# A change to a kernel

A Trainium2 kernel in Tile for eight cores. Each change is traced through the code before it is run; then its result is given, and at the end why.

## The inputs

From the reference program:

~~~python
D_MODEL = 1024
BATCH = 1
SEQ = 2048
DEPTH = 1
D_MIX = D_MODEL
S5_WIDTH = D_MIX // 4
S5_GROUP = 16
S5_GROUPS = S5_WIDTH // S5_GROUP
S5_STATE = 64
S5_MIN_DECAY = 1e-4
GLA_WIDTH = D_MIX // 2
GLA_HEADS = 4
GLA_DV = GLA_WIDTH // GLA_HEADS
GLA_DK = GLA_DV // 2
GLA_KEY_WIDTH = GLA_HEADS * GLA_DK
GLA_GATE_RANK = 16
GLA_TAU = 16.0
GLA_CHUNK = 64
LRU_WIDTH = D_MIX - S5_WIDTH - GLA_WIDTH
LRU_BLOCKS = 8
LRU_BLOCK = LRU_WIDTH // LRU_BLOCKS
LRU_CONV = 4
LRU_C = 8.0
D_FF = 4 * D_MODEL
DEEPNORM_ALPHA = (2 * DEPTH) ** 0.25
DEEPNORM_BETA = (8 * DEPTH) ** -0.25
LN_EPS = 1e-5
RMS_EPS = 1e-6
SPLIT_SIZES = (S5_WIDTH, GLA_KEY_WIDTH, GLA_KEY_WIDTH, GLA_WIDTH, GLA_WIDTH,
               GLA_GATE_RANK, LRU_WIDTH, LRU_WIDTH)
D_IN = sum(SPLIT_SIZES)
kernel_name = 'hymba_style_s5_gla_rglru_deepnorm'
_first_inputs = setup_float32
_narrow_inputs = setup_float32
~~~

The reference program's inputs, by name, type and shape, before any split over the cores:

~~~text
x: bfloat16 [1, 2048, 1024]
ln_in_g: bfloat16 [1024]
ln_in_b: bfloat16 [1024]
w_in: bfloat16 [1, 1024, 2320]
s5_lambda_re: bfloat16 [1, 16, 64]
s5_lambda_im: bfloat16 [1, 16, 64]
s5_log_dt: bfloat16 [1, 16]
s5_b_re: bfloat16 [1, 16, 64, 16]
s5_b_im: bfloat16 [1, 16, 64, 16]
s5_c_re: bfloat16 [1, 16, 16, 64]
s5_c_im: bfloat16 [1, 16, 16, 64]
s5_d: bfloat16 [1, 256]
s5_w_glu: bfloat16 [1, 256, 256]
gla_w_gate_up: bfloat16 [1, 16, 256]
gla_b_gate: bfloat16 [1, 256]
gla_norm_g: bfloat16 [1, 128]
lru_conv_w: bfloat16 [1, 4, 256]
lru_conv_b: bfloat16 [1, 256]
lru_w_r: bfloat16 [1, 8, 32, 32]
lru_b_r: bfloat16 [1, 256]
lru_w_i: bfloat16 [1, 8, 32, 32]
lru_b_i: bfloat16 [1, 256]
lru_lambda: bfloat16 [1, 256]
w_out: bfloat16 [1, 1024, 1024]
ln1_g: bfloat16 [1, 1024]
ln1_b: bfloat16 [1, 1024]
mlp_w1: bfloat16 [1, 1024, 4096]
mlp_w2: bfloat16 [1, 4096, 1024]
ln2_g: bfloat16 [1, 1024]
ln2_b: bfloat16 [1, 1024]
~~~

## The kernel

This version passes the check below. Parts that the changes do not touch are left out, as marked.

~~~python
import math
from contextlib import ExitStack
import numpy as np
import concourse.bass as bass
import concourse.tile as tile
from concourse import mybir
from concourse.masks import make_identity
from concourse.replica_groups import get_cc_xor_peer_info
F32 = mybir.dt.float32
BF16 = mybir.dt.bfloat16
ALU = mybir.AluOpType
ACTF = mybir.ActivationFunctionType
ENG = mybir.EngineType
AXX = mybir.AxisListType.X
ALPHA = 2.0 ** 0.25
LN_EPS = 1e-5
RMS_EPS = 1e-6
MAGIC = 12582912.0
TWO_PI = 6.283185
GROUP = [list(range(8))]
AX = ("core_a", "core_b", "hbm")
def input_shard_spec():
    return {
        "s5_lambda_re": (None, AX, None),
        "s5_lambda_im": (None, AX, None),
        "s5_log_dt": (None, AX),
        "s5_b_re": (None, AX, None, None),
        "s5_b_im": (None, AX, None, None),
        "s5_c_re": (None, AX, None, None),
        "s5_c_im": (None, AX, None, None),
        "s5_d": (None, AX),
    }
def _pid_table():
    t = np.zeros((8, 32), np.float32)
    for p in range(8):
        for q in range(8):
            on = q < p
            t[p, 8 + q] = 1.0 if on else 0.0
            t[p, 16 + q] = 0.0 if on else 1.0
        t[p, 24] = 1.0 if p > 0 else 0.0
    return t
def _const_row():
    k9 = np.array([3, 2, 1, 0, 0, 1, 2, 3, 4], np.float32)
    n64 = 4.0 * np.arange(64, dtype=np.float32)
    e7 = 256.0 * np.arange(6, -1, -1, dtype=np.float32)
    return np.concatenate([k9, n64, e7])[None, :].astype(np.float32).copy()
def kernel(tc: tile.TileContext, ins: dict, outs: list) -> None:
    nc = tc.nc
    out = outs[0]
    V, A, G, T = nc.vector, nc.scalar, nc.gpsimd, nc.tensor
    act = A.activation
    pid = nc.sync.partition_id()
# ... lines 53 to 55 left out
    with ExitStack() as es:
        W = es.enter_context(tc.sbuf_pool(name="wts", bufs=1))
        psp = es.enter_context(tc.psum_pool(name="ps", bufs=1))
        P = es.enter_context(tc.sbuf_pool(name="persist", bufs=1))
        bst = ExitStack()
        S = bst.enter_context(tc.sbuf_pool(name="stageB", bufs=1))
        es.enter_context(tc.manual_schedule(engines={ENG.PE, ENG.Activation, ENG.DVE, ENG.SP, ENG.Pool}))
        def ps(shape, name, dt=F32):
            return psp.tile(shape, dt, name=name, tag="ps", bufs=5)
        def lps(shape, name, dt=F32):
            return psp.tile(shape, dt, name=name, tag="lp", bufs=3)
        def t1(shape, name, dt=BF16):
            return S.tile(shape, dt, name=name, tag="t1", bufs=10)
        def t2(shape, name, dt=F32):
            return S.tile(shape, dt, name=name, tag="t2", bufs=14)
        def t4(shape, name, dt=F32):
            return S.tile(shape, dt, name=name, tag="t4", bufs=4)
        win = S.tile([128, 8, 2320], BF16, name="win")
        wv = ins["w_in"][0].rearrange("(k p) c -> p k c", p=128)
        def ldw(c0, c1):
            nc.sync.dma_start(out=win[:, :, c0:c1], in_=wv[:, :, c0:c1])
        x_own = t4([128, 2, 1024], "x_own", BF16)
# ... lines 78 to 83 left out
        ptb = P.tile([128, 32], F32, name="ptb")
# ... lines 85 to 87 left out
        praw = S.tile([16, 128], BF16, name="praw")
        nc.sync.dma_start(out=praw[12:14, :], in_=ins["lru_b_r"][0].rearrange("(a b) -> a b", a=2))
        nc.sync.dma_start(out=praw[14:16, :], in_=ins["lru_b_i"][0].rearrange("(a b) -> a b", a=2))
        wrr = S.tile([128, 2, 2, 32], BF16, name="wrr")
# ... lines 92 to 97 left out
        prawb = S.tile([17, 128], BF16, name="prawb")
# ... lines 99 to 101 left out
        wglu = S.tile([128, 2, 256], BF16, name="wglu")
        nc.sync.dma_start(out=wglu[:], in_=ins["s5_w_glu"][0].rearrange("(k p) c -> p k c", p=128))
        ctb = S.tile([128, 2, 32], F32, name="ctb")
        bb = S.tile([128, 2, 32], F32, name="bb")
        czp = S.tile([128, 2, 256], BF16, name="czp")
        bbz = S.tile([128, 2, 224], BF16, name="bbz")
        pkA = S.tile([128, 224], F32, name="pkA")
        pkB = S.tile([128, 292], F32, name="pkB")
        pkAb, pkBb = pkA[:].bitcast(BF16), pkB[:].bitcast(BF16)
        blk = S.tile([128, 128], BF16, name="blk")
        ones_seg = t2([128, 8, 64], "ones_seg")
        selp = S.tile([128, 4, 320], BF16, name="selp")
        dm = S.tile([128, 4, 16], F32, name="dm")
        dm1 = S.tile([128, 4, 16], F32, name="dm1")
        dm2 = S.tile([128, 4, 16], F32, name="dm2")
        mask = P.tile([128, 128], F32, name="mask")
# ... lines 118 to 122 left out
        for tl in (ones_seg, dm, dm1, dm2, mask):
            V.memset(tl[:], 1.0)
        V.memset(ones_seg[:, :, 0:1], 0.0)
        V.memset(selp[:].rearrange("p a b -> p (a b)").bitcast(F32), 0.0)
        col = lambda ap: ap.unsqueeze(1)
        lamc = [S.tile([128, 1], BF16, name=f"lamc{i}") for i in range(4)]
        cst_t = S.tile([128, 80], F32, name="cst")
        cst = cst_t[:]
        nc.scalar.dma_start(out=lamc[2][:], in_=ins["s5_log_dt"][0].unsqueeze(1).to_broadcast([2, 64]))
        nc.scalar.dma_start(out=lamc[0][:], in_=col(ins["s5_lambda_re"][0].rearrange("g p -> (g p)")))
        nc.scalar.dma_start(out=lamc[1][:], in_=col(ins["s5_lambda_im"][0].rearrange("g p -> (g p)")))
        nc.scalar.dma_start(out=cst, in_=crow[0:1, :].to_broadcast([128, 80]))
        ident = P.tile([128, 128], BF16, name="ident")
        make_identity(nc, ident[:])
        cm05 = P.tile([128, 8], F32, name="cm05")
        G.memset(cm05[:], -0.5)
        praw1 = S.tile([16, 128], BF16, name="praw1")
        G.dma_start(out=praw1[0:8, :], in_=ins["ln_in_g"][:].rearrange("(a b) -> a b", a=8))
        G.dma_start(out=praw1[8:16, :], in_=ins["ln_in_b"][:].rearrange("(a b) -> a b", a=8))
        craw = S.tile([16, 2, 128], BF16, name="craw")
        braw = S.tile([128, 2, 16], BF16, name="braw")
# ... lines 144 to 146 left out
        wgu = S.tile([17, 256], BF16, name="wgu")
        def prow(r, n, key):
            src = ins[key][:]
            f = src[0] if len(src.shape) == 2 else src[0].rearrange("a b -> (a b)")
            G.dma_start(out=praw[r:r + n, :], in_=f.rearrange("(a b) -> a b", a=n))
        prow(0, 8, "lru_conv_w")
        prow(8, 2, "lru_conv_b")
        prow(10, 2, "lru_lambda")
        gzT = S.tile([17, 256], BF16, name="gzT")
        V.memset(gzT[:], 1.0)
        pay = P.tile([128, 152], F32, name="pay")
        V.memset(pay[:, 128:152], 0.0)
        for b in range(4):
            V.tensor_copy(out=selp[32 * b:32 * b + 32, b, 96 + 32 * b:128 + 32 * b],
                          in_=ident[32 * b:32 * b + 32, 32 * b:32 * b + 32])
        warm = ps([128, 512], "warm")
        def keep_warm(n):
            for i in range(n):
                T.matmul(warm[:, 128 * (i % 4):128 * (i % 4) + 128], lhsT=ident[:], rhs=ident[:], start=True, stop=True, skip_group_check=True)
        keep_warm(44)
        def ln_a(src_halves, n, pool, nm, eps):
            st = pool.tile([128, 2, 6], F32, name=f"st_{nm}")
            for i, s in enumerate(src_halves):
                V.bn_stats(out=st[:n, i, :], in_=s)
            mv = pool.tile([128, 2], F32, name=f"mv_{nm}")
            V.bn_aggr(out=mv[:n], in_=st[:n])
            ve = pool.tile([128, 1], F32, name=f"ve_{nm}")
            V.tensor_scalar(out=ve[:n], in0=mv[:n, 1:2], scalar1=eps, scalar2=None, op0=ALU.add)
            rs = pool.tile([128, 1], F32, name=f"rs_{nm}")
            G.tensor_tensor(out=rs[:n], in0=ve[:n], in1=cm05[:n, 0:1], op=ALU.pow)
            return mv, rs
        xh = t4([128, 2, 1024], "xh", BF16)
        def ln_x(t, mv, rs):
            V.tensor_scalar(out=xh[:, t, :], in0=x_own[:, t, :], scalar1=mv[:, 0:1], scalar2=rs[:],
                            op0=ALU.subtract, op1=ALU.mult)
        sm = S.tile([128, 32], F32, name="sm")
        smn = [0]
        def sc1():
            smn[0] += 1
            return sm[:, smn[0] - 1:smn[0]]
# ... lines 187 to 190 left out
        hs_ = S.tile([3, 6], F32, name="hs_")
# ... lines 192 to 194 left out
        V.tensor_scalar(out=lr, in0=lamc[0][:], scalar1=-1e-4, scalar2=None, op0=ALU.min)
        V.tensor_mul(out=lrdt, in0=lr, in1=dtc)
        V.tensor_scalar(out=thq, in0=lamc[1][:], scalar1=dtc, scalar2=1.0 / (2 * math.pi), op0=ALU.mult, op1=ALU.mult)
        mg = S.tile([128, 80], F32, name="mg")
        act(out=mg[:], in_=cst, func=ACTF.Exp, scale=lrdt)
        A.preload_act_table_set("silu_and_others")
        st1_ = S.tile([128, 2, 6], F32, name="st_in1")
        V.bn_stats(out=st1_[:, 0, :], in_=x_own[:, 1, 0:512])
        V.tensor_scalar(out=thr, in0=thq, scalar1=MAGIC, scalar2=MAGIC, op0=ALU.add, op1=ALU.subtract)
        ln_x(0, *st0)
        G.tensor_scalar(out=hs_[:, 1:2], in0=hs_[:, 0:1], scalar1=-1.0 / 1024.0, scalar2=None, op0=ALU.mult)
        G.dma_start(out=wgu[0:16, :], in_=ins["gla_w_gate_up"][0])
        G.dma_start(out=wgu[16:17, :], in_=ins["gla_b_gate"][:])
        act(out=xhj[:], in_=x_halo[:], func=ACTF.Square, bias=hs_[:, 1:2], accum_out=hs_[:, 2:3])
        V.bn_stats(out=st1_[:, 1, :], in_=x_own[:, 1, 512:1024])
        V.tensor_sub(out=thn, in0=thq, in1=thr)
        mv1 = S.tile([128, 2], F32, name="mv_in1")
        V.bn_aggr(out=mv1[:], in_=st1_[:])
        ph = S.tile([128, 2, 80], F32, name="ph")
        phr = S.tile([128, 2, 80], F32, name="phr")
        V.tensor_scalar(out=ph[:, 0], in0=cst, scalar1=thn, scalar2=None, op0=ALU.mult)
        ve1 = S.tile([128, 1], F32, name="ve_in1")
        V.tensor_scalar(out=ve1[:], in0=mv1[:, 1:2], scalar1=LN_EPS, scalar2=None, op0=ALU.add)
        rs1 = S.tile([128, 1], F32, name="rs_in1")
        G.tensor_tensor(out=rs1[:], in0=ve1[:], in1=cm05[:, 0:1], op=ALU.pow)
        V.tensor_scalar(out=ph[:, 1], in0=cst, scalar1=thn, scalar2=0.25, op0=ALU.mult, op1=ALU.add)
        V.tensor_scalar(out=phr[:], in0=ph[:], scalar1=MAGIC, scalar2=MAGIC, op0=ALU.add, op1=ALU.subtract)
        G.tensor_scalar(out=hs_[:, 3:4], in0=hs_[:, 2:3], scalar1=1.0 / 1024.0, scalar2=LN_EPS, op0=ALU.mult, op1=ALU.add)
        G.tensor_tensor(out=hs_[:, 4:5], in0=hs_[:, 3:4], in1=cm05[0:3, 0:1], op=ALU.pow)
        sc = S.tile([128, 2, 80], F32, name="sc")
        xhh = t2([3, 1024], "xhh", BF16)
        G.dma_start(out=lamc[3][:], in_=ins["s5_d"][0].unsqueeze(0).to_broadcast([4, 32]))
        G.affine_select(out=mask[:], in_=mask[:], compare_op=ALU.is_ge, fill=0.0, base=0,
                        pattern=[[1, 128]], channel_multiplier=-1)
        G.memset(mask[0:64, 64:128], 1.0)
        gpA = S.tile([128, 8, 224], F32, name="gpA")
        gpB = S.tile([128, 8, 292], F32, name="gpB")
        gat = S.tile([128, 8, 152], F32, name="gat")
        cx = ExitStack()
        cc = cx.enter_context(tc.collective(replica_groups=GROUP, shared_outs=[gpA[:], gpB[:], gat[:]], sems=3))
        def gather(i, dst, src):
            inc = cc.remote_dma_broadcast_einops(dst, src, remote_sem=cc.sems[i], repeat="R p f -> S p R f")
            cc.wait_inc(cc.sems[i], inc, acquire=[dst])
        pt1_ps = ps([128, 16], "pt1_ps", BF16)
        T.transpose(pt1_ps[:], praw1[:], ident[0:16, 0:16])
        keep_warm(24)
        ct_ps = ps([128, 2, 16], "ct_ps", BF16)
        PT1 = P.tile([128, 16], F32, name="PT1")
        V.tensor_copy(out=PT1[:], in_=pt1_ps[:])
        ln_x(1, mv1, rs1)
        V.tensor_sub(out=ph[:], in0=ph[:], in1=phr[:])
        act(out=sc[:], in_=ph[:], func=ACTF.Sin, scale=TWO_PI)
        hT = P.tile([128, 8, 256], BF16, name="hT")
        hTh = S.tile([128, 8, 3], BF16, name="hTh")
# ... lines 249 to 261 left out
        V.tensor_scalar(out=xhh[:], in0=x_halo[:], scalar1=hs_[:, 1:2], scalar2=hs_[:, 4:5], op0=ALU.add, op1=ALU.mult)
        for g in range(2):
            V.tensor_copy(out=ctb[64 * g:64 * g + 64, :, 16 * g:16 * g + 16], in_=ct_ps[64 * g:64 * g + 64])
        def zT(dst, c0, m, rhs):
            for k in (0, 4, 1, 5, 2, 6, 3, 7):
                T.matmul(dst, lhsT=win[:, k, c0:c0 + m], rhs=rhs(k), start=(k == 0), stop=(k == 7),
                         skip_group_check=True)
# ... lines 269 to 281 left out
        PT = P.tile([128, 16], F32, name="PT")
        V.tensor_copy(out=PT[:], in_=ptp[:])
        spl = S.tile([128, 5, 2], F32, name="spl")
# ... lines 285 to 290 left out
        s9 = S.tile([128, 2, 9], F32, name="s9")
        V.tensor_mul(out=s9[:], in0=sc[:, :, 0:9], in1=mg[:, 0:9].unsqueeze(1).to_broadcast([128, 2, 9]))
        are, aim = s9[:, 1, 5:6], s9[:, 0, 5:6]
        V.tensor_mul(out=f1, in0=lamc[1][:], in1=lamc[1][:])
        V.tensor_scalar(out=f2, in0=are, scalar1=-1.0, scalar2=None, op0=ALU.add)
        V.scalar_tensor_tensor(out=f1, in0=lr, scalar=lr, in1=f1, op0=ALU.mult, op1=ALU.add)
        V.tensor_mul(out=f3, in0=aim, in1=lamc[1][:])
        V.reciprocal(out=f1, in_=f1)
        V.tensor_mul(out=f5, in0=f2, in1=lamc[1][:])
        V.scalar_tensor_tensor(out=f4, in0=f2, scalar=lr, in1=f3, op0=ALU.mult, op1=ALU.add)
        V.scalar_tensor_tensor(out=f6, in0=aim, scalar=lr, in1=f5, op0=ALU.mult, op1=ALU.subtract)
        hh1 = S.tile([128, 8, 3], F32, name="hh1")
        V.tensor_tensor(out=hh1[:], in0=hph[:, :, 0:3], in1=PT1[:, 0:8].unsqueeze(2).to_broadcast([128, 8, 3]), op=ALU.mult)
        V.tensor_tensor(out=hTh[:], in0=hh1[:], in1=PT1[:, 8:16].unsqueeze(2).to_broadcast([128, 8, 3]), op=ALU.add)
        V.tensor_mul(out=fre, in0=f4, in1=f1)
        V.tensor_mul(out=fim, in0=f6, in1=f1)
# ... lines 307 to 319 left out
        hb = S.tile([128, 4], F32, name="hb")
        G.tensor_scalar(out=hb[:], in0=PT[:, 12:16], scalar1=0.5, scalar2=None, op0=ALU.mult)
        wrbd = S.tile([128, 2, 2, 128], BF16, name="wrbd")
# ... lines 323 to 326 left out
        G.tensor_copy(out=pkAb[:, 256:384].rearrange("p (i n) -> p i n", i=2), in_=sc[:, :, 9:73])
        G.tensor_copy(out=pkA[:, 192:193], in_=mg[:, 10:11])
        bt = S.tile([128, 2, 16], F32, name="bt")
        V.tensor_scalar(out=bt[:, 0], in0=braw[:, 1], scalar1=fim, scalar2=None, op0=ALU.mult)
        V.tensor_scalar(out=bt[:, 1], in0=braw[:, 0], scalar1=fim, scalar2=None, op0=ALU.mult)
# ... lines 332 to 336 left out
        cp = t4([128, 4, 5, 32], "cp")
        def outer(eng, dst, vec, pw, n):
            eng.tensor_tensor(out=dst, in0=vec.unsqueeze(1).to_broadcast([128, n, 32]),
                              in1=pw.unsqueeze(2).to_broadcast([128, n, 32]), op=ALU.mult)
        ez = S.tile([128, 2, 128], BF16, name="ez")
# ... lines 342 to 346 left out
        V.tensor_scalar(out=xb[:, :, 1:4], in0=gz_ps[:, 256:264].rearrange("p (c f) -> p c f", c=2)[:, :, 0:3],
                        scalar1=ptb[:, 24:25], scalar2=None, op0=ALU.mult)
        V.tensor_sub(out=ezv[0], in0=ep[:, 0], in1=ep[:, 1])
        V.tensor_mul(out=pkA[:, 193:223].rearrange("p (i n) -> p i n", i=2)[:, :, 0:7], in0=sc[:, :, 73:80],
                     in1=mg[:, 73:80].unsqueeze(1).to_broadcast([128, 2, 7]))
        V.tensor_add(out=ezv[1], in0=ep[:, 2], in1=ep[:, 3])
# ... lines 353 to 366 left out
        nctb = S.tile([128, 2, 32], F32, name="nctb")
        G.tensor_scalar(out=nctb[:], in0=ctb[:], scalar1=-1.0, scalar2=None, op0=ALU.mult)
# ... lines 369 to 371 left out
        G.tensor_tensor(out=czv[0], in0=cp[:, 0], in1=cp[:, 1], op=ALU.subtract)
        gather(0, gpA[:], pkA[:])
        gpAb = gpA[:].rearrange("p a f -> p (a f)").bitcast(BF16).rearrange("p (a f) -> p a f", a=8)
        G.tensor_scalar(out=spl[:, 1], in0=lam, scalar1=-1.0, scalar2=0.0, op0=ALU.mult, op1=ALU.max)
        G.tensor_tensor(out=spl[:, 1], in0=spl[:, 1], in1=spl[:, 0], op=ALU.add)
        G.tensor_scalar(out=spl[:, 2], in0=spl[:, 1], scalar1=4.0, scalar2=None, op0=ALU.mult)
        G.tensor_scalar(out=spl[:, 3], in0=spl[:, 1], scalar1=-4.0, scalar2=None, op0=ALU.mult)
        lmn = t2([128, 2, 256], "lmn")
        V.scalar_tensor_tensor(out=lmn[:], in0=lg_ps[:], scalar=0.0, in1=lab[:], op0=ALU.min, op1=ALU.subtract)
        bc = t2([128, 512], "bc")
        V.tensor_tensor_scan(out=bc[:], data0=ones_seg[:].rearrange("p a b -> p (a b)"),
                             data1=lmn[:].rearrange("p a b -> p (a b)"), initial=0.0, op0=ALU.mult, op1=ALU.add)
# ... lines 384 to 395 left out
        def vmm(t, ks=range(8)):
            for k in ks:
                T.matmul(vps[t][:], lhsT=hT[:, k, t * 128:(t + 1) * 128], rhs=win[:, k, 768:1280], start=(k == 0), stop=(k == 7))
        u_sb = t1([128, 2, 64, 4], "u_sb")
        th = t4([128, 2, 2, 256], "th")
        sth = S.tile([128, 2], F32, name="sth")
        for c in range(2):
            act(out=th[:, 0, c, :], in_=g_ps[0][:, c, :], func=ACTF.Tanh, scale=0.5, bias=hb[:, c:c + 1], accum_out=sth[:, c:c + 1])
        for c in range(2):
            act(out=th[:, 1, c, :], in_=g_ps[1][:, c, :], func=ACTF.Tanh, scale=0.5, bias=hb[:, 2 + c:3 + c])
        act(out=u_sb[:].rearrange("p a n j -> p a (n j)"), in_=u_ps[:], func=ACTF.Copy)
        eb = t2([128, 512], "eb")
        enb = t2([128, 512], "enb")
        act(out=enb[:], in_=bc[:], func=ACTF.Exp, scale=-1.0 / 16.0)
        act(out=eb[:], in_=bc[:], func=ACTF.Exp, scale=1.0 / 16.0)
        uc = t1([128, 8, 64], "uc")
        uc_ps = ps([128, 8, 64], "uc_ps")
        for a in range(8):
            c, b = a // 4, a % 4
            for j in range(4):
                s0 = 96 + 32 * b - 32 * j
                T.matmul(uc_ps[:, a, :], lhsT=selp[:, b, s0:s0 + 128], rhs=u_sb[:, c, :, j], start=(j == 0), stop=(j == 3),
                         skip_group_check=True)
        a_l = t2([128, 2, 256], "a_l")
        tq = t2([128, 2, 256], "tq")
        for c in range(2):
            act(out=a_l[:, c, :], in_=th[:, 0, c, :], func=ACTF.Exp, scale=spl[:, 3, c:c + 1], bias=spl[:, 3, c:c + 1])
        G.tensor_scalar(out=spl[:, 4], in0=sth[:], scalar1=256.0, scalar2=None, op0=ALU.add)
        G.tensor_tensor(out=spl[:, 4], in0=spl[:, 4], in1=spl[:, 3], op=ALU.mult)
        act(out=pkB[:, 290:292], in_=spl[:, 4], func=ACTF.Exp)
        outer(G, cp[:, 2], nctb[:, 0], s9[:, 0, 4:9], 5)
        outer(G, cp[:, 3], ctb[:, 1], s9[:, 1, 4:9], 5)
        G.tensor_tensor(out=czv[1], in0=cp[:, 2], in1=cp[:, 3], op=ALU.subtract)
        G.tensor_copy(out=bbz[:, :, 96:128], in_=bb[:])
        G.tensor_copy(out=pkBb[:, 0:320].rearrange("p (i w) -> p i w", i=2), in_=czp[:, :, 96:256])
# ... lines 431 to 457 left out
        ebl = S.tile([128, 4, 2], F32, name="ebl")
        wk = S.tile([128, 4, 2], F32, name="wk")
        wq = S.tile([128, 4, 2], F32, name="wq")
        dtl = P.tile([128, 2, 2], F32, name="dtl")
# ... lines 462 to 498 left out
        def s5scan(i):
            V.tensor_tensor_scan(out=gg[:, i].rearrange("p a b -> p (a b)"), data0=mag4[:].rearrange("p a b -> p (a b)"),
                                 data1=rt[:, 2 * i].rearrange("p a b -> p (a b)"), initial=0.0, op0=ALU.mult, op1=ALU.add)
# ... lines 502 to 517 left out
        scW = S.tile([128, 2, 8, 8], F32, name="scW")
# ... lines 519 to 529 left out
        S128 = P.tile([128, 2, 128], F32, name="S128")
# ... lines 531 to 539 left out
        fs = S.tile([128, 4, 8], F32, name="fs")
# ... lines 541 to 547 left out
        PTB = P.tile([128, 17], F32, name="PTB")
        act(out=PTB[:], in_=ptb_ps[:, 0:17], func=ACTF.Copy)
        ng = P.tile([128, 1], F32, name="ng")
# ... lines 551 to 556 left out
        wout = W.tile([128, 8, 1024], BF16, name="wout")
        G.tensor_copy(out=wout[0:1, 0, 0:2], in_=pay[0:1, 134:136])
        nc.sync.dma_start(out=wout[:], in_=ins["w_out"][0].rearrange("(k p) c -> p k c", p=128))
        w1 = [W.tile([128, 8, 1024], BF16, name=f"w1_{g}") for g in range(3)]
        w1v = ins["mlp_w1"][0].rearrange("(k p) c -> p k c", p=128)
        def ld_w1(g):
            for hh in range(2):
                c0 = g * 1024 + hh * 512
                nc.sync.dma_start(out=w1[g][:, :, hh * 512:(hh + 1) * 512], in_=w1v[:, :, c0:c0 + 512])
# ... lines 566 to 572 left out
        def rmm(t, ks):
            for k in ks:
                T.matmul(rps[t][:], lhsT=hT[:, k, t * 128:(t + 1) * 128], rhs=win[:, k, 1280:1792], start=(k == 0), stop=(k == 7))
# ... lines 576 to 597 left out
        wc = S.tile([128, 4, 8], F32, name="wc")
# ... lines 599 to 636 left out
        for q in range(7):
            for p in range(2):
                if p == 1 and q < 5:
                    act(out=gsc[:, q, p], in_=gS[q][:, p], func=ACTF.Copy, scale=wc[:, p, q:q + 1])
                else:
                    V.tensor_scalar(out=gsc[:, q, p], in0=gS[q][:, p], scalar1=wc[:, p, q:q + 1], scalar2=None, op0=ALU.mult)
        act(out=glg[:], in_=lg2[:], func=ACTF.Gelu_apprx_tanh)
        sp_ps = ps([128, 2, 128], "sp_ps")
        for q in range(7):
            T.matmul(sp_ps[:], lhsT=ident[:], rhs=gsc[:, q], start=(q == 0), stop=(q == 6))
        yT = P.tile([128, 8, 256], BF16, name="yT")
        hc = S.tile([128, 2, 8], F32, name="hc")
        hcb = S.tile([128, 3, 8], BF16, name="hcb")
        hbc = lambda i: hcb[:, i].unsqueeze(2).to_broadcast([128, 8, 64])
        sMi, sMr = gpBb[:, :, 448:512], gpBb[:, :, 512:576]
        hx = t4([128, 4, 8, 64], "hx", BF16)
        V.tensor_reduce(out=hc[:, 0], in_=tw[:, 0], axis=AXX, op=ALU.add)
        V.tensor_copy(out=hcb[:, 0], in_=hc[:, 0])
        sb0 = t1([128, 2, 2, 128], "sb0")
        act(out=sb0[:, 0], in_=sp_ps[:], func=ACTF.Copy)
        for p in range(2):
            V.scalar_tensor_tensor(out=sb0[:, 1, p], in0=sp_ps[:, p], scalar=dtl[:, p, 0:1], in1=S128[:, p],
                                   op0=ALU.mult, op1=ALU.add)
        V.tensor_reduce(out=hc[:, 1], in_=tw[:, 2], axis=AXX, op=ALU.add)
        V.tensor_scalar(out=hcb[:, 2], in0=hc[:, 1], scalar1=-1.0, scalar2=None, op0=ALU.mult)
        V.tensor_copy(out=hcb[:, 1], in_=hc[:, 1])
        G.tensor_tensor(out=hx[:, 3], in0=sMi, in1=hbc(0), op=ALU.mult)
        V.tensor_mul(out=hx[:, 0], in0=sMr, in1=hbc(0))
        V.tensor_mul(out=hx[:, 1], in0=sMi, in1=hbc(2))
        V.tensor_mul(out=hx[:, 2], in0=sMr, in1=hbc(1))
        hcl = S.tile([128, 2, 8], F32, name="hcl")
        lc = S.tile([128, 2], F32, name="lc")
        V.tensor_mul(out=hcl[:], in0=gat[:, :, 132:134].rearrange("p q c -> p c q"), in1=wc[:, 2:4])
        V.tensor_reduce(out=lc[:], in_=hcl[:], axis=AXX, op=ALU.add)
        rmm(1, range(4))
        for t in range(2):
# ... lines 673 to 680 left out
        ss = S.tile([128, 8], F32, name="ss")
        sq = t2([128, 8, 128], "sq", BF16)
        rr = S.tile([128, 8], F32, name="rr")
        pieces = [(h % 2, t, h // 2, h) for t in range(2) for h in range(4)]
        for ix, (par, t, p, h) in enumerate(pieces):
            src = o_ps[par][:, t, p, :]
            act(out=sq[:, ix], in_=src, func=ACTF.Square, scale=128.0 ** -0.5, accum_out=ss[:, ix:ix + 1])
        act(out=tr[:, 1], in_=rps[1][:], func=ACTF.Tanh, scale=0.5)
        V.scalar_tensor_tensor(out=sr[:, 0], in0=tr[:, 0], scalar=1.0, in1=rps[0][:], op0=ALU.add, op1=ALU.mult)
        V.scalar_tensor_tensor(out=sr[:, 1], in0=tr[:, 1], scalar=1.0, in1=rps[1][:], op0=ALU.add, op1=ALU.mult)
        for t in range(2):
            G.tensor_scalar(out=ss[:, 4 * t:4 * t + 4], in0=ss[:, 4 * t:4 * t + 4], scalar1=RMS_EPS, scalar2=None, op0=ALU.add)
            G.tensor_tensor(out=rr[:, 4 * t:4 * t + 4], in0=ss[:, 4 * t:4 * t + 4], in1=cm05[:, 0:4], op=ALU.pow)
        for i, cc_ in ((0, 0), (1, 0), (2, 1), (3, 1)):
            for a in range(8):
                T.matmul(y_ps[:, a, :], lhsT=cz(cc_, a), rhs=hx[:, i, a, :], start=False, stop=(i == 3),
                         skip_group_check=True)
        yc = t1([128, 8, 64], "yc")
        act(out=yc[:], in_=y_ps[:], func=ACTF.Gelu_apprx_tanh)
        yg = t2([128, 2, 4, 128], "yg", BF16)
        def ygated(t):
            for ix, (par, t_, p, h) in enumerate(pieces):
                if t_ == t:
                    V.scalar_tensor_tensor(out=yg[:, t, h, :], in0=o_ps[par][:, t, p, :], scalar=rr[:, ix:ix + 1],
                                           in1=sr[:, t, h * 128:(h + 1) * 128], op0=ALU.mult, op1=ALU.mult)
# ... lines 706 to 711 left out
        def wo_first(t, n):
            for kk in range(4):
                k = 4 * n + kk
                T.matmul(mx[t][n][:, kk * 128:(kk + 1) * 128], lhsT=hT[:, k, t * 128:(t + 1) * 128], rhs=ident[:],
                         start=(kk == 0), stop=False, skip_group_check=True)
        def wo(t, n, ks, last):
            for k in ks:
                T.matmul(mx[t][n][:], lhsT=yT[:, k, t * 128:(t + 1) * 128], rhs=wout[:, k, n * 512:(n + 1) * 512],
                         start=False, stop=(last and k == ks[-1]), skip_group_check=True)
        ys_ps = ps([128, 2, 64, 4], "ys_ps")
        gl_ps = ps([128, 2, 256], "gl_ps")
        yg_ps = ps([128, 4, 256], "yg_ps", BF16)
        mx[0] = [ps([128, 512], f"mx0{n}") for n in range(2)]
        mx[1] = [lps([128, 512], f"mx1{n}") for n in range(2)]
        for n in range(2):
            wo_first(0, n)
        for c in range(2):
            for j in range(4):
                for b in range(4):
                    s0 = 96 + 32 * j - 32 * b
                    T.matmul(ys_ps[:, c, :, j], lhsT=selp[:, j, s0:s0 + 128], rhs=yc[:, 4 * c + b, :], start=(b == 0), stop=(b == 3),
                             skip_group_check=True)
        ysT = t1([128, 2, 256], "ysT")
        act(out=ysT[:], in_=ys_ps[:].rearrange("p a n j -> p a (n j)"), func=ACTF.Copy)
        def ygT(t):
            for h in range(4):
                T.transpose(yg_ps[:, h, t * 128:(t + 1) * 128], yg[:, t, h, :], ident[:])
            act(out=yT[:, 2:6, t * 128:(t + 1) * 128], in_=yg_ps[:, :, t * 128:(t + 1) * 128], func=ACTF.Copy, scale=ng[:])
        ygT(0)
        wo_first(1, 0)
# ... lines 742 to 752 left out
        for n in range(2):
            wo(0, n, [2, 3, 4, 5, 0, 1], True)
        wo_first(1, 1)
        bst.close()
        M = es.enter_context(tc.sbuf_pool(name="mlp", bufs=1, reuse_waits="tile"))
        w1.append(M.tile([128, 8, 1024], BF16, name="w1_3"))
        ld_w1(3)
        w2 = [M.tile([128, 4, 1024], BF16, name=f"w2_{g}") for g in range(8)]
        w2v = ins["mlp_w2"][0].rearrange("(k p) c -> p k c", p=128)
        g2b = M.tile([128, 2, 1024], BF16, name="g2b")
        for g in range(8):
            nc.sync.dma_start(out=w2[g][:], in_=w2v[:, g * 4:(g + 1) * 4, :])
        nc.sync.dma_start(out=g2b[:, 0, :], in_=ins["ln2_g"][:].partition_broadcast(128))
        nc.sync.dma_start(out=g2b[:, 1, :], in_=ins["ln2_b"][:].partition_broadcast(128))
        h1T = M.tile([128, 8, 256], BF16, name="h1T")
        xm = M.tile([128, 2, 1024], BF16, name="xm")
        h1p = [[ps([128, 4, 128], f"h1p0{i}", BF16) for i in range(2)]]
        fps = {0: ps([128, 2, 256], "f_ps0"), 1: lps([128, 2, 256], "f_ps1")}
        h1p.append([lps([128, 4, 128], f"h1p1{i}", BF16) for i in range(2)])
        for g in (2, 3):
            fps[g] = ps([128, 2, 256], f"f_ps{g}")
        fT = M.tile([128, 32, 256], BF16, name="fT")
        def w1mm(f_ps, g, r0, r1):
            for m in range(2):
                c_ = (2 * g + m) * 128
                for k in (0, 4, 1, 5, 2, 6, 3, 7):
                    T.matmul(f_ps[:, m, r0:r1], lhsT=w1[c_ // 1024][:, k, c_ % 1024:c_ % 1024 + 128], rhs=h1T[:, k, r0:r1],
                             start=(k == 0), stop=(k == 7), skip_group_check=True)
        def fin(f_ps, g):
            rl = M.tile([128, 2, 256], BF16, name="rl", tag="rl", bufs=3)
            act(out=rl[:], in_=f_ps[:], func=ACTF.Relu, scale=ALPHA ** -0.5)
            V.tensor_mul(out=fT[:, 2 * g:2 * g + 2, :], in0=rl[:], in1=rl[:])
        l1 = {}
        def l1_stat(t, n):
            if n == 0:
                l1[t] = P.tile([128, 2, 6], F32, name=f"st_l1{t}")
            V.bn_stats(out=l1[t][:, n, :], in_=mx[t][n][:])
        def l1_norm(t):
            mv = P.tile([128, 2], F32, name=f"mv_l1{t}")
            V.bn_aggr(out=mv[:], in_=l1[t][:])
            ve = P.tile([128, 1], F32, name=f"ve_l1{t}")
            V.tensor_scalar(out=ve[:], in0=mv[:, 1:2], scalar1=LN_EPS / ALPHA ** 2, scalar2=None, op0=ALU.add)
            rs = P.tile([128, 1], F32, name=f"rs_l1{t}")
            G.tensor_tensor(out=rs[:], in0=ve[:], in1=cm05[:, 0:1], op=ALU.pow)
            nb = P.tile([128, 1], F32, name=f"nb{t}")
            V.scalar_tensor_tensor(out=nb[:], in0=mv[:, 0:1], scalar=-1.0, in1=rs[:], op0=ALU.mult, op1=ALU.mult)
            V.tensor_scalar(out=xm[:, t, 0:512], in0=mx[t][0][:], scalar1=mv[:, 0:1], scalar2=rs[:],
                            op0=ALU.subtract, op1=ALU.mult)
            act(out=xm[:, t, 512:1024], in_=mx[t][1][:], func=ACTF.Identity, scale=rs[:], bias=nb[:])
        def l1_T(t):
            for i in range(2):
                for k in range(4):
                    T.transpose(h1p[t][i][:, k, :], xm[:, t, (4 * i + k) * 128:(4 * i + k + 1) * 128], ident[:])
        def l1_evac(t):
            for k in range(4):
                r = slice(t * 128, (t + 1) * 128)
                V.tensor_scalar(out=h1T[:, k, r], in0=h1p[t][0][:, k, :], scalar1=PTB[:, k:k + 1], scalar2=PTB[:, 8 + k:9 + k],
                                op0=ALU.mult, op1=ALU.add)
                act(out=h1T[:, 4 + k, r], in_=h1p[t][1][:, k, :], func=ACTF.Identity, scale=PTB[:, 4 + k:5 + k],
                    bias=PTB[:, 12 + k:13 + k])
# ... lines 813 to 832 left out
            f_ps = ps([128, 2, 256], f"f_ps{g}")
            w1mm(f_ps, g, 0, 256)
            fin(f_ps, g)
        every = [W.tile([128, 2, 8, 512], BF16, name=f"every{t}", tag=f"w1_{t}") for t in range(2)]
        yo = M.tile([128, 2, 1024], BF16, name="yo")
        yf = M.tile([128, 2, 512], F32, name="yf")
        xo = M.tile([128, 2, 512], BF16, name="xo")
        ov = out[0].rearrange("(r t p) c -> t p r c", r=8, t=2)
        def peer(arm, r):
            return get_cc_xor_peer_info(arm.logical - arm.logical % 8 + r, r, node_id_4=arm.node_id_4)
        def to_rank0(cc, sem, t, n):
            dst = every[t][:, n]
            src = yo[:, t, n * 512:(n + 1) * 512]
            for arm in tc.SwitchCoreId([ENG.Pool, ENG.SP], n=128):
                rank = arm.logical % 8
                if rank == 0:
                    cc.wait_entry_barrier(synchronizes=[dst])
                    cc.wait_inc(sem, sum(bin(peer(arm, r).peer_dma_mask).count("1") for r in range(1, 8)), acquire=[dst])
                    cols = slice(n * 512, (n + 1) * 512)
                    nc.sync.dma_start(out=ov[t][:, 0, cols], in_=src)
                    nc.sync.dma_start(out=ov[t][:, 1:8, cols], in_=dst[:, 1:8, :])
                else:
                    p = peer(arm, rank)
                    cc.remote_dma(dst[:, rank], src, remote_sem=sem, pid=p.peer_pid, routing_id=p.peer_routing_id,
                                  dma_engine_mask=p.peer_dma_mask)
        with tc.collective(replica_groups=GROUP, shared_outs=[every[0][:], every[1][:]], sems=4) as cc:
            for t in range(2):
                parts = [(0, 512), (512, 512)] if t == 0 else [(0, 512), (512, 256), (768, 256)]
                fx = [ps([128, w], f"fx{t}{c0}") for c0, w in parts]
                st = P.tile([128, 3, 6], F32, name=f"st_l2{t}")
                for i, (c0, w) in enumerate(parts):
                    for kk in range(w // 128):
                        k = c0 // 128 + kk
                        T.matmul(fx[i][:, kk * 128:(kk + 1) * 128], lhsT=h1T[:, k, t * 128:(t + 1) * 128], rhs=ident[:],
                                 start=(kk == 0), stop=False, skip_group_check=True)
                    for k in range(32):
                        T.matmul(fx[i][:], lhsT=fT[:, k, t * 128:(t + 1) * 128], rhs=w2[k // 4][:, k % 4, c0:c0 + w],
                                 start=False, stop=(k == 31), skip_group_check=True)
                    V.bn_stats(out=st[:, i, :], in_=fx[i][:])
                mv = P.tile([128, 2], F32, name=f"mv_l2{t}")
                V.bn_aggr(out=mv[:], in_=st[:, 0:len(parts)])
                rs = P.tile([128, 1], F32, name=f"rs_l2{t}")
                ve = P.tile([128, 1], F32, name=f"ve_l2{t}")
                V.tensor_scalar(out=ve[:], in0=mv[:, 1:2], scalar1=LN_EPS / ALPHA ** 2, scalar2=None, op0=ALU.add)
                G.tensor_tensor(out=rs[:], in0=ve[:], in1=cm05[:, 0:1], op=ALU.pow)
                V.scalar_tensor_tensor(out=yf[:, t], in0=fx[0][:], scalar=mv[:, 0:1], in1=g2b[:, 0, 0:512],
                                       op0=ALU.subtract, op1=ALU.mult)
                nb = P.tile([128, 1], F32, name=f"nb_l2{t}")
                V.scalar_tensor_tensor(out=nb[:], in0=mv[:, 0:1], scalar=-1.0, in1=rs[:], op0=ALU.mult, op1=ALU.mult)
                V.scalar_tensor_tensor(out=yo[:, t, 0:512], in0=yf[:, t], scalar=rs[:], in1=g2b[:, 1, 0:512],
                                       op0=ALU.mult, op1=ALU.add)
                for i, (c0, w) in enumerate(parts):
                    if i:
                        act(out=xo[:, t, c0 - 512:c0 - 512 + w], in_=fx[i][:], func=ACTF.Identity, scale=rs[:], bias=nb[:])
                to_rank0(cc, cc.sems[2 * t], t, 0)
                V.tensor_mul(out=xo[:, t], in0=xo[:, t], in1=g2b[:, 0, 512:1024])
                V.tensor_add(out=yo[:, t, 512:1024], in0=xo[:, t], in1=g2b[:, 1, 512:1024])
                to_rank0(cc, cc.sems[2 * t + 1], t, 1)
~~~

## The check

Each version is built for the chip and then run in the instruction-level simulator with its race detector on. The run must end, and the outputs must be finite and agree with the reference within bounds. A version can fail by a data race, a semaphore race, a deadlock, NaN or inf, wrong values, a read of memory that it has not written, or a refusal by the build. The simulator fills memory that was never written with NaN and refuses most reads of bytes that still belong to an earlier tile. Tile gives a tile its slot at its first write; tiles of one tag take their slots in the order in which the code first writes them, while other ready work may be reordered; a deadlock over slots is found when the kernel is built. The race detector takes semaphore waits and drains, with what follows from them, as order. Queue order serves between TensorE's matmuls and transposes, except in the row-tile case below; on another engine it does not order a compute instruction's write after an earlier compute instruction's read, whatever the distance. It also counts as data races, when nothing orders them, two engines on one PSUM bank and 32-partition quadrant, reads included; two matmuls from different row tiles of one tiling mode into one bank and quadrant; and two Pool instructions in which different Q7 cores both read or both write the same 16 partitions, the cores being counted from each operand's start partition. A wait on an engine's compute instruction covers its earlier compute instructions. Most reads of SBUF or PSUM bytes last written under another tensor's name are refused, padding included.

## Change 1, to the kernel above

~~~diff
--- before.py
+++ after.py
@@ -110,7 +110,6 @@
         pkAb, pkBb = pkA[:].bitcast(BF16), pkB[:].bitcast(BF16)
         blk = S.tile([128, 128], BF16, name="blk")
         ones_seg = t2([128, 8, 64], "ones_seg")
-        selp = S.tile([128, 4, 320], BF16, name="selp")
         dm = S.tile([128, 4, 16], F32, name="dm")
         dm1 = S.tile([128, 4, 16], F32, name="dm1")
         dm2 = S.tile([128, 4, 16], F32, name="dm2")
@@ -123,7 +122,6 @@
         for tl in (ones_seg, dm, dm1, dm2, mask):
             V.memset(tl[:], 1.0)
         V.memset(ones_seg[:, :, 0:1], 0.0)
-        V.memset(selp[:].rearrange("p a b -> p (a b)").bitcast(F32), 0.0)
         col = lambda ap: ap.unsqueeze(1)
         lamc = [S.tile([128, 1], BF16, name=f"lamc{i}") for i in range(4)]
         cst_t = S.tile([128, 80], F32, name="cst")
@@ -156,9 +154,6 @@
         V.memset(gzT[:], 1.0)
         pay = P.tile([128, 152], F32, name="pay")
         V.memset(pay[:, 128:152], 0.0)
-        for b in range(4):
-            V.tensor_copy(out=selp[32 * b:32 * b + 32, b, 96 + 32 * b:128 + 32 * b],
-                          in_=ident[32 * b:32 * b + 32, 32 * b:32 * b + 32])
         warm = ps([128, 512], "warm")
         def keep_warm(n):
             for i in range(n):
@@ -410,12 +405,11 @@
         act(out=eb[:], in_=bc[:], func=ACTF.Exp, scale=1.0 / 16.0)
         uc = t1([128, 8, 64], "uc")
         uc_ps = ps([128, 8, 64], "uc_ps")
-        for a in range(8):
-            c, b = a // 4, a % 4
-            for j in range(4):
-                s0 = 96 + 32 * b - 32 * j
-                T.matmul(uc_ps[:, a, :], lhsT=selp[:, b, s0:s0 + 128], rhs=u_sb[:, c, :, j], start=(j == 0), stop=(j == 3),
-                         skip_group_check=True)
+        for d in range(4):
+            for b in range(4):
+                j = (b + d) % 4
+                rb, rj = slice(32 * b, 32 * b + 32), slice(32 * j, 32 * j + 32)
+                T.matmul(uc_ps[rj, b:8:4, :], lhsT=ident[rb, rb], rhs=u_sb[rb, :, :, j], start=True, stop=True, skip_group_check=True)
         a_l = t2([128, 2, 256], "a_l")
         tq = t2([128, 2, 256], "tq")
         for c in range(2):
@@ -646,24 +640,23 @@
             T.matmul(sp_ps[:], lhsT=ident[:], rhs=gsc[:, q], start=(q == 0), stop=(q == 6))
         yT = P.tile([128, 8, 256], BF16, name="yT")
         hc = S.tile([128, 2, 8], F32, name="hc")
-        hcb = S.tile([128, 3, 8], BF16, name="hcb")
+        hcb = S.tile([128, 2, 8], BF16, name="hcb")
         hbc = lambda i: hcb[:, i].unsqueeze(2).to_broadcast([128, 8, 64])
         sMi, sMr = gpBb[:, :, 448:512], gpBb[:, :, 512:576]
         hx = t4([128, 4, 8, 64], "hx", BF16)
-        V.tensor_reduce(out=hc[:, 0], in_=tw[:, 0], axis=AXX, op=ALU.add)
-        V.tensor_copy(out=hcb[:, 0], in_=hc[:, 0])
+        V.tensor_reduce(out=hc[:], in_=tw[:, 0:4:2], axis=AXX, op=ALU.add)
+        V.tensor_copy(out=hcb[:], in_=hc[:])
+        G.tensor_tensor(out=hx[:, 3], in0=sMi, in1=hbc(0), op=ALU.mult)
+        V.tensor_mul(out=hx[:, 0], in0=sMr, in1=hbc(0))
         sb0 = t1([128, 2, 2, 128], "sb0")
         act(out=sb0[:, 0], in_=sp_ps[:], func=ACTF.Copy)
         for p in range(2):
             V.scalar_tensor_tensor(out=sb0[:, 1, p], in0=sp_ps[:, p], scalar=dtl[:, p, 0:1], in1=S128[:, p],
                                    op0=ALU.mult, op1=ALU.add)
-        V.tensor_reduce(out=hc[:, 1], in_=tw[:, 2], axis=AXX, op=ALU.add)
-        V.tensor_scalar(out=hcb[:, 2], in0=hc[:, 1], scalar1=-1.0, scalar2=None, op0=ALU.mult)
-        V.tensor_copy(out=hcb[:, 1], in_=hc[:, 1])
-        G.tensor_tensor(out=hx[:, 3], in0=sMi, in1=hbc(0), op=ALU.mult)
-        V.tensor_mul(out=hx[:, 0], in0=sMr, in1=hbc(0))
-        V.tensor_mul(out=hx[:, 1], in0=sMi, in1=hbc(2))
+        V.tensor_mul(out=hx[:, 1], in0=sMi, in1=hbc(1))
+        V.tensor_sub(out=hx[:, 0], in0=hx[:, 0], in1=hx[:, 1])
         V.tensor_mul(out=hx[:, 2], in0=sMr, in1=hbc(1))
+        V.tensor_add(out=hx[:, 2], in0=hx[:, 2], in1=hx[:, 3])
         hcl = S.tile([128, 2, 8], F32, name="hcl")
         lc = S.tile([128, 2], F32, name="lc")
         V.tensor_mul(out=hcl[:], in0=gat[:, :, 132:134].rearrange("p q c -> p c q"), in1=wc[:, 2:4])
@@ -691,9 +684,9 @@
         for t in range(2):
             G.tensor_scalar(out=ss[:, 4 * t:4 * t + 4], in0=ss[:, 4 * t:4 * t + 4], scalar1=RMS_EPS, scalar2=None, op0=ALU.add)
             G.tensor_tensor(out=rr[:, 4 * t:4 * t + 4], in0=ss[:, 4 * t:4 * t + 4], in1=cm05[:, 0:4], op=ALU.pow)
-        for i, cc_ in ((0, 0), (1, 0), (2, 1), (3, 1)):
+        for i in range(2):
             for a in range(8):
-                T.matmul(y_ps[:, a, :], lhsT=cz(cc_, a), rhs=hx[:, i, a, :], start=False, stop=(i == 3),
+                T.matmul(y_ps[:, a, :], lhsT=cz(i, a), rhs=hx[:, 2 * i, a, :], start=False, stop=(i == 1),
                          skip_group_check=True)
         yc = t1([128, 8, 64], "yc")
         act(out=yc[:], in_=y_ps[:], func=ACTF.Gelu_apprx_tanh)
@@ -725,12 +718,11 @@
         mx[1] = [lps([128, 512], f"mx1{n}") for n in range(2)]
         for n in range(2):
             wo_first(0, n)
-        for c in range(2):
-            for j in range(4):
-                for b in range(4):
-                    s0 = 96 + 32 * j - 32 * b
-                    T.matmul(ys_ps[:, c, :, j], lhsT=selp[:, j, s0:s0 + 128], rhs=yc[:, 4 * c + b, :], start=(b == 0), stop=(b == 3),
-                             skip_group_check=True)
+        for d in range(4):
+            for b in range(4):
+                j = (b + d) % 4
+                rb, rj = slice(32 * b, 32 * b + 32), slice(32 * j, 32 * j + 32)
+                T.matmul(ys_ps[rb, :, :, j], lhsT=ident[rj, rj], rhs=yc[rj, b:8:4, :], start=True, stop=True, skip_group_check=True)
         ysT = t1([128, 2, 256], "ysT")
         act(out=ysT[:], in_=ys_ps[:].rearrange("p a n j -> p a (n j)"), func=ACTF.Copy)
         def ygT(t):
@@ -760,10 +752,13 @@
         w2 = [M.tile([128, 4, 1024], BF16, name=f"w2_{g}") for g in range(8)]
         w2v = ins["mlp_w2"][0].rearrange("(k p) c -> p k c", p=128)
         g2b = M.tile([128, 2, 1024], BF16, name="g2b")
+        g1b = M.tile([128, 2, 1024], BF16, name="g1b")
         for g in range(8):
             nc.sync.dma_start(out=w2[g][:], in_=w2v[:, g * 4:(g + 1) * 4, :])
         nc.sync.dma_start(out=g2b[:, 0, :], in_=ins["ln2_g"][:].partition_broadcast(128))
         nc.sync.dma_start(out=g2b[:, 1, :], in_=ins["ln2_b"][:].partition_broadcast(128))
+        nc.sync.dma_start(out=g1b[:, 0, :], in_=ins["ln1_g"][:].partition_broadcast(128))
+        nc.sync.dma_start(out=g1b[:, 1, :], in_=ins["ln1_b"][:].partition_broadcast(128))
         h1T = M.tile([128, 8, 256], BF16, name="h1T")
         xm = M.tile([128, 2, 1024], BF16, name="xm")
         h1p = [[ps([128, 4, 128], f"h1p0{i}", BF16) for i in range(2)]]
@@ -833,58 +828,78 @@
             f_ps = ps([128, 2, 256], f"f_ps{g}")
             w1mm(f_ps, g, 0, 256)
             fin(f_ps, g)
-        every = [W.tile([128, 2, 8, 512], BF16, name=f"every{t}", tag=f"w1_{t}") for t in range(2)]
+        hr = M.tile([128, 2, 1024], BF16, name="hr")
+        for t in range(2):
+            G.tensor_tensor(out=hr[:, t], in0=xm[:, t], in1=g1b[:, 0], op=ALU.mult)
+            G.tensor_tensor(out=hr[:, t], in0=hr[:, t], in1=g1b[:, 1], op=ALU.add)
+        every = [W.tile([128, 8, 1024], BF16, name=f"every{t}", tag=f"w1_{t}") for t in range(2)]
         yo = M.tile([128, 2, 1024], BF16, name="yo")
         yf = M.tile([128, 2, 512], F32, name="yf")
+        zf = M.tile([128, 512], F32, name="zf")
         xo = M.tile([128, 2, 512], BF16, name="xo")
         ov = out[0].rearrange("(r t p) c -> t p r c", r=8, t=2)
         def peer(arm, r):
             return get_cc_xor_peer_info(arm.logical - arm.logical % 8 + r, r, node_id_4=arm.node_id_4)
-        def to_rank0(cc, sem, t, n):
-            dst = every[t][:, n]
-            src = yo[:, t, n * 512:(n + 1) * 512]
+        def to_rank0(cc, sem, t, c0, w):
+            dst = every[t][:].rearrange("p r c -> p (r c)")[:, 8 * c0:8 * (c0 + w)].rearrange("p (r c) -> p r c", r=8)
             for arm in tc.SwitchCoreId([ENG.Pool, ENG.SP], n=128):
                 rank = arm.logical % 8
                 if rank == 0:
-                    cc.wait_entry_barrier(synchronizes=[dst])
+                    if c0 == 0:
+                        cc.wait_entry_barrier(synchronizes=[dst])
+                        nc.sync.dma_start(out=ov[t][:, 0, :], in_=yo[:, t, :])
                     cc.wait_inc(sem, sum(bin(peer(arm, r).peer_dma_mask).count("1") for r in range(1, 8)), acquire=[dst])
-                    cols = slice(n * 512, (n + 1) * 512)
-                    nc.sync.dma_start(out=ov[t][:, 0, cols], in_=src)
-                    nc.sync.dma_start(out=ov[t][:, 1:8, cols], in_=dst[:, 1:8, :])
+                    nc.sync.dma_start(out=ov[t][:, 1:8, c0:c0 + w], in_=dst[:, 1:8, :])
                 else:
                     p = peer(arm, rank)
-                    cc.remote_dma(dst[:, rank], src, remote_sem=sem, pid=p.peer_pid, routing_id=p.peer_routing_id,
+                    cc.remote_dma(dst[:, rank], yo[:, t, c0:c0 + w], remote_sem=sem, pid=p.peer_pid, routing_id=p.peer_routing_id,
                                   dma_engine_mask=p.peer_dma_mask)
         with tc.collective(replica_groups=GROUP, shared_outs=[every[0][:], every[1][:]], sems=4) as cc:
             for t in range(2):
                 parts = [(0, 512), (512, 512)] if t == 0 else [(0, 512), (512, 256), (768, 256)]
                 fx = [ps([128, w], f"fx{t}{c0}") for c0, w in parts]
                 st = P.tile([128, 3, 6], F32, name=f"st_l2{t}")
+                z = []
                 for i, (c0, w) in enumerate(parts):
-                    for kk in range(w // 128):
-                        k = c0 // 128 + kk
-                        T.matmul(fx[i][:, kk * 128:(kk + 1) * 128], lhsT=h1T[:, k, t * 128:(t + 1) * 128], rhs=ident[:],
-                                 start=(kk == 0), stop=False, skip_group_check=True)
+                    last = t == 1 and i == 2
+                    if last:
+                        for kk in range(w // 128):
+                            k = c0 // 128 + kk
+                            T.matmul(fx[i][:, kk * 128:(kk + 1) * 128], lhsT=h1T[:, k, t * 128:(t + 1) * 128], rhs=ident[:],
+                                     start=(kk == 0), stop=False, skip_group_check=True)
                     for k in range(32):
                         T.matmul(fx[i][:], lhsT=fT[:, k, t * 128:(t + 1) * 128], rhs=w2[k // 4][:, k % 4, c0:c0 + w],
-                                 start=False, stop=(k == 31), skip_group_check=True)
-                    V.bn_stats(out=st[:, i, :], in_=fx[i][:])
+                                 start=(k == 0 and not last), stop=(k == 31), skip_group_check=True)
+                    if last:
+                        z.append(fx[i][:])
+                    else:
+                        z.append(yf[:, t] if i == 0 else zf[:, 0:w])
+                        V.tensor_tensor(out=z[i], in0=fx[i][:], in1=hr[:, t, c0:c0 + w], op=ALU.add)
+                    V.bn_stats(out=st[:, i, :], in_=z[i])
                 mv = P.tile([128, 2], F32, name=f"mv_l2{t}")
                 V.bn_aggr(out=mv[:], in_=st[:, 0:len(parts)])
                 rs = P.tile([128, 1], F32, name=f"rs_l2{t}")
                 ve = P.tile([128, 1], F32, name=f"ve_l2{t}")
                 V.tensor_scalar(out=ve[:], in0=mv[:, 1:2], scalar1=LN_EPS / ALPHA ** 2, scalar2=None, op0=ALU.add)
                 G.tensor_tensor(out=rs[:], in0=ve[:], in1=cm05[:, 0:1], op=ALU.pow)
-                V.scalar_tensor_tensor(out=yf[:, t], in0=fx[0][:], scalar=mv[:, 0:1], in1=g2b[:, 0, 0:512],
-                                       op0=ALU.subtract, op1=ALU.mult)
+                for h in range(2):
+                    cs_ = slice(256 * h, 256 * h + 256)
+                    V.scalar_tensor_tensor(out=yf[:, t, cs_], in0=yf[:, t, cs_], scalar=mv[:, 0:1], in1=g2b[:, 0, cs_],
+                                           op0=ALU.subtract, op1=ALU.mult)
                 nb = P.tile([128, 1], F32, name=f"nb_l2{t}")
                 V.scalar_tensor_tensor(out=nb[:], in0=mv[:, 0:1], scalar=-1.0, in1=rs[:], op0=ALU.mult, op1=ALU.mult)
-                V.scalar_tensor_tensor(out=yo[:, t, 0:512], in0=yf[:, t], scalar=rs[:], in1=g2b[:, 1, 0:512],
-                                       op0=ALU.mult, op1=ALU.add)
                 for i, (c0, w) in enumerate(parts):
                     if i:
-                        act(out=xo[:, t, c0 - 512:c0 - 512 + w], in_=fx[i][:], func=ACTF.Identity, scale=rs[:], bias=nb[:])
-                to_rank0(cc, cc.sems[2 * t], t, 0)
+                        act(out=xo[:, t, c0 - 512:c0 - 512 + w], in_=z[i], func=ACTF.Identity, scale=rs[:], bias=nb[:])
+                for h in range(2):
+                    cs_ = slice(256 * h, 256 * h + 256)
+                    V.scalar_tensor_tensor(out=yo[:, t, cs_], in0=yf[:, t, cs_], scalar=rs[:], in1=g2b[:, 1, cs_],
+                                           op0=ALU.mult, op1=ALU.add)
                 V.tensor_mul(out=xo[:, t], in0=xo[:, t], in1=g2b[:, 0, 512:1024])
                 V.tensor_add(out=yo[:, t, 512:1024], in0=xo[:, t], in1=g2b[:, 1, 512:1024])
-                to_rank0(cc, cc.sems[2 * t + 1], t, 1)
+                if t == 0:
+                    to_rank0(cc, cc.sems[0], 0, 0, 1024)
+                else:
+                    to_rank0(cc, cc.sems[1], 1, 0, 256)
+                    to_rank0(cc, cc.sems[2], 1, 256, 256)
+                    to_rank0(cc, cc.sems[3], 1, 512, 512)
~~~

### Trace

1. The diff, hunk by hunk.
 - `selp` (bf16 [128,4,320]) goes, with its memset and its four `V.tensor_copy` writes.
 - `uc_ps`: 32 matmuls with K=128 become 16 matmuls on `ident[rb, rb]`, output `uc_ps[rj, b:8:4, :]`; one PSUM bank of tag "ps".
 - `hcb` shrinks to two rows; `hc` is reduced in one instruction; `hx` rows are combined on VectorE before the matmul.
 - `y_ps`: 32 matmuls become 16, on `hx[:, 0]` and `hx[:, 2]`.
 - `ys_ps`: 32 matmuls become 16, output `ys_ps[rb, :, :, j]`.
 - `g1b`, `hr`, `zf` are new in pool M; two DMAs on SP and four Pool instructions are added.
 - `every` becomes [128,8,1024]; `to_rank0` takes `c0, w`; semaphores 0 to 3 are reassigned.
 - The last loop adds `hr` on VectorE, except in the last part, and splits the column work in halves.

2. Removal of `selp`. Its printed readers were the `uc_ps` and `ys_ps` loops, and both now read `ident`. `ident` lives in pool P, is written by `make_identity`, and lasts to the end. No printed reader of `selp` remains.

3. Index mapping of `uc_ps`. Before, `selp[32b+i, b, 96+32b+i] = 1` and `s0 = 96+32b-32j`, so column m of the slice is 32j+i. Row 32j+i of `uc_ps[:, 4c+b]` received `u_sb[32b+i, c, :, j]`. Now `rj` is rows 32j to 32j+31, `b:8:4` is a=b and a=b+4 (c=0 and 1), and the 32x32 identity carries row 32b+i to 32j+i. For b=3, d=3: j=2, output rows 64..95, a=3 and 7, input rows 96..127, j=2. Shapes are [32,2,64] on both sides. Each of the 16 (b,j) pairs occurs once, so the values are right.

4. Are the operands legal? `lhsT` and `rhs` both start at partition 32b, and the output starts at 32j. The Trainium skill (TensorE: Matmul & The Clock Gate) takes the row tile from where the inputs start and the column tile from where the output starts, at 0/32/64/96. Each output stays in one 2 KiB bank (8*64*4 = 2048 bytes). Legal.

5. `start=True` on every matmul: does clearing bits lose data? The PSUM page says that `first_mm` clears bits and leaves the data. No group has a second matmul, so nothing is added later and the clears are harmless.

6. Order of the `uc_ps` writes. Trips by (row tile b, quadrant j):
 - d=0: (0,0), (1,1), (2,2), (3,3).
 - d=1: (0,1), (1,2), (2,3), (3,0).
 - d=2: (0,2), (1,3), (2,0), (3,1).
 - d=3: (0,3), (1,0), (2,1), (3,2).
 Within one d the quadrants differ. Across d, quadrant 1 of the bank is written by row tile 1 in the second matmul and by row tile 0 in the fifth. The columns differ (a=1,5 against a=0,4), but bank and quadrant are the same, and both are 32x32 tiles of one mode.

7. Does anything order those two? All sixteen matmuls read `ident` and `u_sb`, ready before the first of them. No instruction of another engine lies between them in the dependencies, so the fifth has no semaphore to wait on that follows the second. Queue order is what remains. The PSUM page states that different row tiles cannot access one bank at the same time and that software has to synchronise them; it reports error 1004 for one bank and quadrant. Tile leaves two TensorE instructions to queue order, and its safety excludes exactly different row tiles into one bank. The check likewise withholds queue order across row tiles. The rotation by d only spaces the writes by about three matmuls; distance is not a wait. This is an unordered pair on every schedule.

8. `ys_ps` has the same form: row tile j from `yc[rj, ...]`, quadrant b. d=0 writes (row tile 1, quadrant 1); d=1 has b=1, j=2, so row tile 2 writes quadrant 1. `ys_ps` is 2*64*4*4 = 2048 bytes, one bank. A second set of unordered pairs. Its values match the old loop: row 32b+i gets `yc[32j+i, 4c+b, :]` through a shift between j and b, with the old `s0 = 96+32j-32b`, so only the order is at fault.

9. `hx`. Old sum: cz0*(sMr*h0) + cz0*(-sMi*h1) + cz1*(sMr*h1) + cz1*(sMi*h0). New: `hx[:, 0]` becomes sMr*h0 - sMi*h1, and `hx[:, 2]` becomes sMr*h1 + sMi*h0. `stop=(i == 1)` is the last. The algebra agrees, at the cost of one more bf16 rounding. The Pool write of `hx[:, 3]` is ordered before its VectorE read by Tile's tracked dependency. `tw[:, 0:4:2]` picks rows 0 and 2, as before; the declaration of `tw` is left out.

10. Space, at the end of the kernel, per partition.
 - W: four 16384 = 65536.
 - M before: 16384 + 65536 + 4096*3 + 16384 + 3072 + 4096 + 4096 + 2048 = 123904; added 4096 + 4096 + 2048 = 10240; sum 134144.
 - Printed P tiles with padding to 32 bytes: 11040 for the long-lived tiles and 832 for statistics, 11872.
 - Total 211552 against about 208 KiB (about 212,800), so about 1,200 bytes remain. Left-out lines may hold more P tiles, so this is not settled, but the printed lines fit.

11. `hr` on Pool: SBUF operands only, all 128 partitions from 0, so each Q7 core stays on its own 16. `hr = xm*g1 + b1` replaces the h1T-by-identity matmuls, and `start=(k == 0 and not last)` opens the groups that lost them. The last part keeps its identity matmuls, so z holds the same sum throughout. `zf` is reused in place; Tile orders the next write after the ScalarE read.

12. `to_rank0`. For t=1 the pieces are 0:256, 256:512 and 512:1024, laid out at elements 0:2048, 2048:4096 and 4096:8192, disjoint. Rank 0 copies the whole of `yo[:, t, :]` at c0=0, and both halves of `yo` are already written by then. Semaphores 0 to 3 each serve one transfer. `wait_entry_barrier` for t=1 now names only the first piece; what it promises for the other two lies in the builder, so no verdict rests on it.

13. Weighing. The `uc_ps` loop is met first among the certain faults, and `ys_ps` repeats it. Row tiles 1 and 0 write one bank and quadrant with only queue order between them, which the check counts as a data race. A refusal for space is possible from unseen tiles but not shown. The forecast is a data race at `uc_ps`.

Verdict before the run: it fails with a data race (chance of passing: 5 in 100).

### Result

The version failed with a data race.

~~~text
concourse.bass_interp.WorkerRaceCondition: Worker process crashed during simulation: 1 (exit code 1), 2 (exit code 1), 3 (exit code 1), 4 (exit code 1), 5 (exit code 1), 6 (exit code 1), 7 (exit code 1), 8 (exit code 1)
Worker 1 raised bass_rust.PsumBankConflict: PSUM bank conflict (core 0): PE WRITE(uc_ps_589) and the earlier PE WRITE(uc_ps_589) both use PSUM bank 0, partitions 32-63, and nothing orders them: the earlier instruction is PE instruction #416 and engine PE is only synchronized with PE instructions through #380. PSUM collision: two Tensor Engine matmuls from different row tiles (stationary operands at SBUF partitions 32 and 0, tiling mode 32x32) write the same PSUM bank quadrant (partitions 32-63 and 32-63) without ordering. The PE array runs different row tiles of one tiling mode concurrently; o [cut]
Prior Instruction I-591 :  PE Matmult out=[dt.float32@uc_ps_589_set+16448:[[512, 32], [256, 2], [1, 64]]] in=[dt.bfloat16@u_sb_576_set+16385:[[512, 32], [4, 128]], dt.bfloat16@ident_176_set+4128:[[128, 32], [1, 32]]] start_tensor_calc=True stop_tensor_calc=True tile_size=(32, 32) tile_position=(32, 32) ldweights=False  layer=timed_kernel
Current Instruction I-594 :  PE Matmult out=[dt.float32@uc_ps_589_set+16384:[[512, 32], [256, 2], [1, 64]]] in=[dt.bfloat16@u_sb_576_set+1:[[512, 32], [4, 128]], dt.bfloat16@ident_176_set:[[128, 32], [1, 32]]] start_tensor_calc=True stop_tensor_calc=True tile_size=(32, 32) tile_position=(0, 32) ldweights=False  layer=timed_kernel
Prior Instruction Traceback:
File "kernel.py", line 412, in kernel
T.matmul(uc_ps[rj, b:8:4, :], lhsT=ident[rb, rb], rhs=u_sb[rb, :, :, j], start=True, stop=True, skip_group_check=True)
~~~

## Trying a fix

Steps 6 and 7 found it: I-591, at tile_position=(32, 32), is the second `uc_ps` matmul; I-594, at (0, 32), is the fifth. PE instruction #416 lies beyond the synchronized #380. Step 8's `ys_ps` shares it. Full-height `ident` columns put every matmul on one row tile.

~~~diff
--- before.py
+++ after.py
@@ -410,5 +410,5 @@
                 j = (b + d) % 4
                 rb, rj = slice(32 * b, 32 * b + 32), slice(32 * j, 32 * j + 32)
-                T.matmul(uc_ps[rj, b:8:4, :], lhsT=ident[rb, rb], rhs=u_sb[rb, :, :, j], start=True, stop=True, skip_group_check=True)
+                T.matmul(uc_ps[rj, b:8:4, :], lhsT=ident[:, rb], rhs=u_sb[:, :, :, j], start=True, stop=True, skip_group_check=True)
         a_l = t2([128, 2, 256], "a_l")
         tq = t2([128, 2, 256], "tq")
@@ -723,5 +723,5 @@
                 j = (b + d) % 4
                 rb, rj = slice(32 * b, 32 * b + 32), slice(32 * j, 32 * j + 32)
-                T.matmul(ys_ps[rb, :, :, j], lhsT=ident[rj, rj], rhs=yc[rj, b:8:4, :], start=True, stop=True, skip_group_check=True)
+                T.matmul(ys_ps[rb, :, :, j], lhsT=ident[:, rj], rhs=yc[:, b:8:4, :], start=True, stop=True, skip_group_check=True)
         ysT = t1([128, 2, 256], "ysT")
         act(out=ysT[:], in_=ys_ps[:].rearrange("p a n j -> p a (n j)"), func=ACTF.Copy)
~~~

With K=128 all 32 matmuls start at partition 0, so no two row tiles meet in a bank and queue order serves. Column 32b+i of `ident` picks only row 32b+i; the other rows are finite and add zero. Counts, banks and space stay as they were. The main risk is a fault hidden until now: the barrier for t=1 that names one piece, or the left-out shape of `tw`. A pass is likelier than not. Chance of passing: 77 in 100.

The patched version passed the check.

The run confirms that full-height operands end the conflict in the simulator; the patched version was not run on a chip. The patch cures the fault, and adds no wait. It keeps the removal of `selp` and the 16 matmuls per loop, and gives up the 32-row tiles and any overlap between row tiles. The `ys_ps` line was patched in the same run, so its half was not tested alone. The printed code shows no further place to mend.

## Why change 1 failed

The rule that decides is on the PSUM page of the Trainium skill: different row tiles may not access one PSUM bank at the same time, and software has to keep them apart. Disjoint columns do not help. Before the change, `selp[:, b, s0:s0 + 128]` and `selp[:, j, s0:s0 + 128]` spanned all 128 partitions, so there was one row tile and queue order served. A chip could go wrong too, if the two writes overlap in time: the page measured error 1004 from four fp32 columns per matmul, and these write 2*64 = 128.

The trace in hindsight. The forecast was right, by the real cause, and steps 6 and 7 decided it. One detail of step 7 is loose: in issue order, two successive writes to one quadrant of `uc_ps` are three or seven matmuls apart, not about three throughout; this does not touch the verdict. Step 8's second fault, in `ys_ps`, was never reached in a run before it was patched. Recounted, step 10's growth of 10240 and its total of 211552 agree with their own terms. The patched version keeps these allocations and passes, so the space doubt is settled, and so, for the simulator, are step 12's doubt over `wait_entry_barrier` and step 9's over the declaration of `tw`.

To carry over. When full-height matmuls are split into 32-row tiles, list row tile against bank and quadrant for each write; two writes from different row tiles of one tiling mode that meet in one bank and quadrant need an order beyond queue order, such as a wait, whatever the issue order or columns. Otherwise keep them from meeting, with one row tile for all or a bank for each row tile.
